# A change to a kernel

A Trainium2 kernel in raw Bass. Each change is traced through the code before it is run; then its result is given, and at the end why.

## The inputs

From the reference program:

~~~python
D_MODEL = 2048
BATCH = 1
SEQ = 256
DEPTH = 1
GRID_W = 64
CTX_LEN = 256
MIX_W = D_MODEL
GDN_W = MIX_W // 2
HYENA_W = MIX_W - GDN_W
GDN_HEADS = 8
GDN_HEAD_DIM = GDN_W // GDN_HEADS
GDN_CONV = 5
GDN_CHUNK = 64
HYENA_CONV = 3
HYENA_EMB = 33
HYENA_FILTER_W = 64
HYENA_DECAY_TARGET = 1e-2
HYENA_FAST_PCT = 0.3
HYENA_SLOW_PCT = 1.5
D_FF = ((8 * D_MODEL // 3 + 255) // 256) * 256
EPS = 1e-6
COL_K = 0
COL_V = COL_K + GDN_W
COL_Q = COL_V + GDN_W
COL_BETA = COL_Q + GDN_W
COL_Z = COL_BETA + 4 * GDN_HEADS
COL_HY = COL_Z + GDN_W
IN_COLS = COL_HY + 3 * HYENA_W
kernel_name = "hybrid_gdn_hyena_prefix_dit_block"
~~~

The reference program's inputs, by name, type and shape:

~~~text
x: float32 [1, 256, 2048]
c: float32 [1, 2048]
ctx: float32 [1, 256, 2048]
c_ctx: float32 [2048]
w_mod: float32 [1, 2048, 12288]
b_mod: float32 [1, 12288]
norm_pre_mix: float32 [1, 2048]
norm_post_mix: float32 [1, 2048]
norm_pre_ffn: float32 [1, 2048]
norm_post_ffn: float32 [1, 2048]
w_in: float32 [1, 2048, 7200]
conv_qkv: float32 [1, 5, 3072]
a_log: float32 [1, 2, 8]
dt_bias: float32 [1, 2, 8]
gdn_norm: float32 [1, 128]
conv_hy: float32 [1, 3, 3072]
conv_hy_b: float32 [1, 3072]
filt_w1: float32 [1, 33, 64]
filt_b1: float32 [1, 64]
filt_freq1: float32 [1, 64]
filt_w2: float32 [1, 64, 64]
filt_b2: float32 [1, 64]
filt_freq2: float32 [1, 64]
filt_w3: float32 [1, 64, 64]
filt_b3: float32 [1, 64]
filt_freq3: float32 [1, 64]
filt_w4: float32 [1, 64, 2048]
hyena_bias: float32 [1, 1024]
w_out: float32 [1, 2048, 2048]
w_gate: float32 [1, 2048, 5632]
w_up: float32 [1, 2048, 5632]
w_down: float32 [1, 5632, 2048]
~~~

## The kernel

This version passes the check below. Parts that the changes do not touch are left out, as marked.

~~~python
from contextlib import ExitStack
import numpy as np
import concourse.bass as bass
from concourse import mybir
F32 = mybir.dt.float32
F32R = mybir.dt.float32r
BF16 = mybir.dt.bfloat16
I32 = mybir.dt.int32
ALU = mybir.AluOpType
ACT = mybir.ActivationFunctionType
P = 128
D = 2048
KT_N = D // P
SEQ = 256
TOK = 512
CH = 128
NCHUNK = TOK // CH
HEADS = 8
# ... lines 19 to 30 left out
ORDER = ((2, 3, 0, 1), (3, 2, 1, 0))
# ... lines 32 to 40 left out
class Stream:
# ... lines 42 to 51 left out
    def tile(self, p, i, j):
        return p.base + p.n * i + j
    def gap(self, slots, t):
        return next((t - u for u in range(t - 1, -1, -1) if slots[u] == slots[t]), None)
    def free(self, slots, p, i, j):
# ... lines 57 to 60 left out
        return None if g is None else self.tile(p, i, j) - g + 1
# ... lines 62 to 69 left out
    def refill(self, p, i, j):
        if isinstance(i, int):
            t = self.tile(p, i, j)
            return [self.at(u) for u in range(t + 1, min(t + 4, self.total)) if self.release[u] == t]
        found = None
        for n in range(p.iters if p.joined else p.iters - 1):
            t = self.tile(p, n, j)
            ahead = [u - t for u in range(t + 1, min(t + 4, self.total)) if self.release[u] == t]
            if found is None:
                found = ahead
            if found != ahead:
                raise ValueError(f"{p.name}: tile {j} is followed by {found} and {ahead}")
        return [(p, i + (j + a) // p.n, (j + a) % p.n) for a in found]
    def landed(self, p, i, j):
        s = p.raw[j]
        before = sum(1 for t in range(p.base) if self.raw[t] == s)
# ... lines 86 to 103 left out
    C, S = np.cos(t * w), np.sin(t * w)
# ... lines 105 to 118 left out
def build(nc, A, out):
    ctx = ExitStack()
    with ctx:
# ... lines 122 to 140 left out
        modc = at("mod", 128, [P, 2, 96])
        bmod = at("bmod", 128.75, [P, 96])
        taps = at("taps", 129.125, [P, HEADS, 15])
        hytaps = at("hytaps", 129.625, [P, HEADS, 9])
        hybias = at("hy_biases", 129.90625, [P, HEADS, 3])
        small = at("small", 130, [P, 64])
        cvec = at("c_vec", 130.5, [P, 3, 2 * KT_N])
        hv = [at(f"head_vectors{u}", kb, [P, 7 * NCHUNK * 2]) for u, kb in enumerate((131, 205.0625))]
# ... lines 149 to 167 left out
        qT = at("q_T", G0_, [P, 2, P])
# ... lines 169 to 171 left out
        ktok, vtok, kT, qe = ([at(f"{n}{u}", G0_ + 14 + 8 * u + 2 * q, [P, NCHUNK, P]) for u in range(2)]
                              for q, n in enumerate(("k_tok", "v_tok", "k_T", "qe")))
        bZ = [at(f"Z{d}", G0_ + 30 + 2 * d, [P, NCHUNK, P]) for d in range(2)]
# ... lines 175 to 183 left out
        xc = at("xc", 156, [P, KT_N, TOK])
        xsq = [at(f"x_sq{u}", kb, [P, 4, TOK]) for u, kb in enumerate((188, 148))]
        rr = at("rms", 192, [P, 3, TOK])
        rows = at("mod_rows", 198, [P, TOK])
        cpad = at("c_padded", 201.0625, [P, KT_N, 32])
        sel = at("row_select", 203.0625, [P, 2])
        gw = at("w_gates", 120, [P, KT_N, 2, 16])
        gw_raw = at("w_gates_raw", 96, [P, KT_N, 4, 32])
# ... lines 192 to 198 stand in the diff
        mtile_o = [at(f"w_mod_tile_o{s}", 188 + 8 * s, [P, TILE]) for s in range(2)]
        macc_d = at("w_mod_sum_d", 22, [P, 512])
        mpiece_d = [at(f"w_mod_piece_d{s}", 24 + 2 * s, [P, 512]) for s in range(4)]
        gb = at("gate_rows", 158.0625, [P, 2, TOK])
        filt = at("filt", 8, [P, 2, 2 * HY_CH])
# ... lines 204 to 212 left out
        kri = at("k_re_im", 32, [P, KT_N, TOK])[:, :, SEQ:]
# ... lines 214 to 232 left out
        uh = at("ff_up", 122, [P, 2, SEQ])
# ... lines 234 to 240 left out
        G = [ctx.enter_context(nc.psum_tensor(f"g{i}", [P, 512], F32)) for i in range(6)]
        O = [ctx.enter_context(nc.psum_tensor(f"o{i}", [P, 512], F32)) for i in range(2)]
        H0, Hf = Phase("head0", 3, 1, [2, 1, 0], [0, 3, 0]), Phase("heads_first", 6, 1, [1, 0] * 3, [1, 0] * 3)
        H = Phase("heads", 12, 3, [1, 0] * 6, [1, 0] * 6, joined=True)
        HT = Phase("heads_tail", 11, 1, [1, 0] * 5 + [1], [1, 0] * 5 + [1])
# ... lines 246 to 249 left out
        DN = Phase("down", 44, 1, split=[1, 0] * 22, loads=[2 if q in (2, 5, 8) else 1 for q in range(DN_TILES)] * 4)
        st = Stream([H0, Hf, H, HT, W0, W, Fa0, Fa, Fb, DN])
        st.plan()
        N_CONST, N_HEAD_CONST = 2, 6
# ... lines 254 to 261 left out
        DNK = 11
        kri_d = nc.dram_tensor("k_re_im_spilled", (P, KT_N, SEQ), F32, kind="Internal").ap()
        landed = [sem(f"raw_landed{s}") for s in range(RAW_SLOTS)]
        hi_ready, lo_ready, w_used = sem("w_hi_ready"), sem("w_lo_ready"), sem("w_tile_used")
        head_consts_in = sem("head_consts_in")
        c_in, consts_in, res_in, stored = sem("c_in"), sem("consts_in"), sem("res_in"), sem("stored")
        x_in = [sem(f"x_in{j}") for j in range(4)]
        cs_ready, cs_act, xsq_done, xsum_done, xn_done = sem("c_ready"), sem("c_act"), sem("x_squared"), sem("x_summed"), sem("x_normed")
        xsq_used, xsum_rows = sem("x_sq_used"), sem("x_sum_rows")
        mod_landed = [sem(f"mod_landed{s}") for s in range(len(mraw))]
        lev_in, rates_in, rates_pe, win_ready = sem("lev_in"), sem("window_rates_in"), sem("window_rates_spread"), sem("window_ready")
        mod_used, rows_out, rows_t, mod_cols = sem("mod_tile_used"), sem("mod_rows_out"), sem("mod_rows_t"), sem("mod_cols")
# ... lines 274 to 278 left out
        gates_act, gates_dve, gates_t = sem("gates_act"), sem("gates_dve"), sem("gates_pe")
        gw_in, gw_packed, gparts, gparts_out, gsum = sem("gate_weights_in"), sem("gate_weights_packed"), sem("gate_parts"), sem("gate_parts_out"), sem("gates_summed")
        evac, taps_done, tanh_st, silu_done = sem("head_tile_out"), sem("conv_taps_done"), sem("conv_tanh"), sem("silu_done")
# ... lines 282 to 333 left out
        def tile_number(p, i, j):
            return st.tile(p, i, j)
# ... lines 336 to 354 left out
        BETA, HALF_BETA, EG, NEG_BETA_EG, E_REM, E_LAST, BETA_GAP = range(7)
        X, Y, Z, F, OO = G[0], G[1], G[2], (G[3], G[4]), G[5]
# ... lines 357 to 377 left out
        def split_hi(e, p, i, j):
            e.wait_ge(landed[p.raw[j]], st.landed(p, i, j))
            e.copy(whi[p.split[j]][:], raw[p.raw[j]][:]).then_inc(hi_ready, 1)
        def split_lo(e, p, i, j):
            e.wait_ge(hi_ready, st.tile(p, i, j) + 1)
            e.tensor_tensor(wlo[p.split[j]][:], raw[p.raw[j]][:], whi[p.split[j]][:].bitcast(F32),
                            ALU.subtract).then_inc(lo_ready, 1)
        def refill(e, split, p, i, j):
            e.wait_ge(w_used, st.tile(p, i, j) + 1)
            for u in st.refill(p, i, j):
                split(e, *u)
# ... lines 389 to 534 left out
        def uh_pe(pe, h, taps):
            pe.wait_ge(taps_done, taps)
# ... lines 537 to 541 left out
        def head_piece(pe, p, i, j, kind, k0, k1):
# ... lines 543 to 553 left out
            if k1 == KT_N:
                last.then_inc(w_used, 1)
# ... lines 556 to 608 left out
        def first_out_piece(pe, j, q):
# ... lines 610 to 620 left out
            if q == 3:
                last.then_inc(w_used, 1)
        def gates_pe(pe, slot):
            if slot == 1:
                pe.wait_ge(gates_dve, 2)
                for c in range(NCHUNK):
                    last = pe.transpose(G[0][:, c * 64:c * 64 + 48], gb[0:48, 0, c * P:(c + 1) * P], IDN[0:48, 0:48])
                last.then_inc(gates_t, 1)
            elif slot == 3:
                pe.wait_ge(gates_dve, 3)
                for d in range(2):
                    pe.matmul(G[1][:, d * 32:(d + 1) * 32], TRI[d], gt[:, :, 8 * d:8 * d + 8], start=True, stop=True)
                pe.matmul(G[2][:, 0:64], ONES, gt[:, :, :], start=True, stop=True).then_inc(gates_t, 1)
        def head_pe(pe, p, i, j0, g, u):
            def pr(n):
                t, q = (n // 8, n % 8) if n < 16 else (2 + (n - 16) // 4, (n - 16) % 4)
                w = 2 if n < 16 else 4
                head_piece(pe, p, i, j0 + t, HEAD_TILES[t], w * q, w * q + w)
            def inv(step):
                inverse_pe(pe, g, u, step)
            def scan(step):
                if not (isinstance(g, int) and g == 0):
                    scan_pe_(pe, g - 1, 1 - u, step)
            def uh():
                if not (isinstance(g, int) and g == 0):
                    uh_pe(pe, g - 1, taps_count(g - 1, 5))
            def mod():
                mod_column_sum(pe, 16 * g + 16, [macc_h], F[1])
            def late_row():
# ... lines 650 to 664 stand in the diff
                if n < 44:
                    head_piece(pe, HT, 0, n // 4, TAIL_TILES[n // 4], 4 * (n % 4), 4 * (n % 4) + 4)
                else:
                    first_out_piece(pe, n // 4 - 11, n % 4)
            def inv(step):
                inverse_pe(pe, g, u, step)
            def scan(step):
                scan_pe_(pe, g - 1, 1 - u, step)
            def scan2(step):
                scan_pe_(pe, g, u, step)
            def uh():
                uh_pe(pe, g - 1, taps_count(g - 1, 5))
# ... lines 677 to 682 left out
            uh(); pr(0); scan("z0"); pr(1); scan("s0"); inv("tok"); scan("k1"); pr(2); scan("z1"); inv("dec"); scan("s1")
            pr(3); scan("k2"); inv("dT"); pr(4); scan("z2"); pr(5); scan("s2"); pr(6); scan("k3"); inv("kT"); inv("qT"); pr(7)
            inv("kk"); scan("o2"); scan("z3"); pr(8); pr(9); inv("u"); scan("o3"); pr(10); inv("Y1"); pr(11); pr(12)
            inv("UT1"); pr(13); inv("DN2"); inv("Y2"); scan("tr"); pr(14); inv("UT2"); pr(15); inv("DN3"); inv("Y3")
            pr(16); inv("UT3"); pr(17); inv("DN4"); inv("Y4"); pr(18); inv("UT4"); pr(19); inv("DN5"); inv("Y5"); pr(20)
            inv("UT5"); pr(21); inv("DN6"); inv("Y6"); uh2(); pr(22); inv("UT6"); pr(23); hu(0); scan2("z0"); pr(24); scan2("s0"); hu(1)
            scan2("k1"); hu(2); scan2("z1"); pr(25); scan2("s1"); pr(26); hb(0); pr(27); scan2("k2"); pr(28); hu(3); pr(29)
# ... lines 690 to 693 left out
        def _(pe):
            def chunk(m, *between):
                for j in range(4):
                    t = 4 * m + j
                    s = MOD_SLOT[t]
                    pe.wait_ge(mod_landed[s], 16 * MOD_SLOT[:t + 1].count(s))
                    if j == 0 and m >= 2:
                        pe.wait_ge(rows_out, m - 1)
                    if t == 28:
                        pe.wait_ge(fl_act, 11)
                    for kk in range(4):
                        last = pe.matmul(mod_bank(m)[32 * kk:32 * kk + 32, :], cpad[:, 4 * j + kk],
                                         mraw[s][:, kk * 512:(kk + 1) * 512], start=(j == 0), stop=(j == 3))
                    last.then_inc(mod_used, 1)
                    if j == 0 and m:
                        rows_to_columns(m - 1)
                    if j < len(between):
                        between[j]()
# ... lines 712 to 718 left out
            def gates_part(i):
                if i == 0:
                    pe.wait_ge(gw_packed, 1)
                pe.wait_ge(h_hi, 4 * i + 4)
                for g in range(4):
                    last = pe.matmul(G[2][32 * g:32 * g + 32, :], gw[:, 4 * i + g].rearrange("p a r -> p (a r)"), xc[:, 4 * i + g], start=(i == 0), stop=(i == 3))
                last.then_inc(gparts, 1)
            def gates_sum():
                pe.wait_ge(gparts_out, 1)
                pe.matmul(G[2][0:64, :], gsel[:].rearrange("p a q r -> p (a q r)"), rr[:, 2], start=True, stop=True).then_inc(gsum, 1)
# ... lines 729 to 733 left out
            def squares_sum():
                pe.wait_ge(xsum_rows, 1)
                pe.matmul(G[2][:, :], ONES, rr[:, 2], start=True, stop=True).then_inc(xsum_done, 1)
# ... lines 737 to 749 left out
            def spin(n):
                for _ in range(n):
                    pe.matmul(G[5][:, :], ONES, sqt[:, 0:4 * P], start=True, stop=True)
# ... lines 753 to 757 left out
            def spectra(n0, n1):
                for n in range(n0, n1):
                    spectrum(n)
            def k_part(k0, k1):
                head_piece(pe, H0, 0, 0, "k", k0, k1)
            def v_part(k0, k1):
                head_piece(pe, H0, 0, 1, "v", k0, k1)
            def q_part(k0, k1):
                head_piece(pe, H0, 0, 2, "q", k0, k1)
            pe.wait_ge(c_in, 32)
            rates()
            mlp(0)
            mlp(1)
            pe.wait_ge(cs_ready, 1)
            chunk(0, lambda: (squares(0), squares(1), mlp(2)), lambda: (squares(2), spin(2), taps_(0, 3)),
                  lambda: (squares(3), squares_sum(), taps_(3, 8)))
# ... lines 774 to 794 stand in the diff
            first_chunk(3)
            q_part(12, KT_N)
            head_pe(pe, Hf, 0, 0, 0, 0)
            for i in range(H.iters):
                head_pe(pe, H, i, 0, 2 * i + 1, 1)
                head_pe(pe, H, i, 6, 2 * i + 2, 0)
            tail_pe(pe)
            def out_tile(j):
                pe.wait_ge(wo_free, j + 3)
                mm_term(pe, O[j % 2][:, :SEQ], W, 0, j, lambda k: mh[:, k], lambda k: ml[:, k], 0, 3 * KT_N).then_inc(w_used, 1)
# ... lines 805 to 831 left out
            def ff_tiles(p, i, m0, j0=0):
                for j in range(j0, 4):
                    b = (O[0], O[1], G[2], G[3])[j]
                    pe.wait_ge(hi_ready, st.tile(p, i, j) + 1)
# ... lines 836 to 838 left out
                    pe.wait_ge(lo_ready, st.tile(p, i, j) + 1)
                    for k in range(KT_N):
                        last = mm_lower(pe, b, p.split[j], k, h2h[:, k], k == KT_N - 1)
                    last.then_inc(w_used, 1)
            tile_ready(pe, Fa0, 0, 1)
            pe.wait_ge(ff_act, 1)
            for k in range(KT_N):
                pe.wait_ge(h2_lo, k + 1)
                for j in range(2):
                    last = mm_pair(pe, O[j], Fa0.split[j], k, h2[:, k], h2h[:, k], k == 0, k == KT_N - 1)
                    if k == KT_N - 1:
                        last.then_inc(w_used, 1)
# ... lines 851 to 855 left out
            for i in range(DN.iters):
                for j in range(DN.n):
# ... lines 858 to 872 left out
                    last.then_inc(w_used, 1)
# ... lines 874 to 883 left out
        def inverse_act(act, h, u, step):
# ... lines 885 to 891 left out
            elif step == "be":
                w_iv(act, h - 1, "A")
                for c in range(NCHUNK):
                    last = act.activation(bBeta[:, c], TRI[1], ACT.Identity, scale=hvv[u][:, BETA_GAP, c, 0:1],
                                          bias=hvv[u][:, BETA, c, 1:2])
# ... lines 897 to 934 left out
        def scan_act_(act, h, u, step):
# ... lines 936 to 942 left out
            for d in BOTH:
                w_sp(act, d, h, f"z{n}")
                if n < 3:
                    act.activation(vs[d][:], F[d][:, at_chunk(0)], ACT.Copy,
                                   scale=hvv[u][:, E_REM, ORDER[d][n], d:d + 1]).then_inc(scan_act[d], 1)
                if n >= 2:
                    act.copy(vt[d][:, 1], F[d][:, at_chunk(0)]).then_inc(scan_act[d], 1)
        def uh_act(act, h):
            act.wait_ge(uh_t, h + 1)
            act.copy(utok[:, :, bass.ds(h * P, P)], OO[:, 2 * P:4 * P].rearrange("p (t n) -> p t n", t=2)).then_inc(uh_out, 1)
# ... lines 953 to 955 left out
        def filter_evac(act, q):
            part, f, n = q // 4, (q // 2) % 2, q % 2
            act.wait_ge(fl_pe, 12 + q)
            act.copy(kri_f[part][:, f, 2 * n:2 * n + 2], G[3 + q % 3][:, :].rearrange("p (c n) -> p c n", c=2)).then_inc(fl_act, 1)
        @block.scalar
        def _(act):
# ... lines 962 to 967 left out
            act.activation(cvec[:, 1], cvec[:, 0], ACT.Tanh, scale=0.5).then_inc(cs_act, 1)
# ... lines 969 to 975 left out
            def rows_evac(m):
                act.wait_ge(mod_used, 4 * m + 4)
                if m:
                    act.wait_ge(rows_t, m)
                act.copy(rows[:], mod_bank(m)[:, :]).then_inc(rows_out, 1)
            def h_part(i):
                act.wait_ge(scal_ready, i + 1)
                for k in range(4 * i, 4 * i + 4):
                    act.activation(xc[:, k, 0:SEQ], xc[:, k, 0:SEQ], ACT.Identity, bias=modc[:, 0, k:k + 1],
                                   scale=scal[:, 0, 0, k:k + 1])
                act.drain()
                for k in range(4 * i, 4 * i + 4):
                    act.wait_ge(hx_ready, k + 1)
                    act.copy(hh[:, k], xc[:, k]).then_inc(h_hi, 1)
# ... lines 990 to 1002 left out
            act.activation(rr[:, 2], G[0][:, :], ACT.Copy, scale=1.0 / 32).then_inc(xsum_rows, 1)
# ... lines 1004 to 1013 left out
            filter_evac(act, 5)
            act.wait_ge(mod_used, 16)
            act.wait_ge(gw_in, 16)
            act.copy(gw[:], gw_raw[:, :, 0:2, 0:16]).then_inc(gw_packed, 1)
            split_hi(act, H0, 0, 0)
            filter_evac(act, 6)
# ... lines 1020 to 1046 stand in the diff
                    act.wait_ge(taps_done, taps_count(h - 1, t - 1))
                else:
                    wait_count(act, taps_done, taps_count(h - 2, 5))
                w_ip(act, h - 1, "tok")
                o, s = O[p.split[j] % 2], 1 if t == 2 else 2
                view = o[:, :s * SEQ].rearrange("p (s n) -> p s n", s=s)
                act.copy(pre[:, 0:s, 2:2 + SEQ], view)
                act.activation(silu[t][:], view, ACT.Copy, scale=middle).then_inc(evac, 1)
            def evac_z(p, i, j, h):
                tile_done(act, p, i, j)
                wait_count(act, zs_done, h)
                act.copy(zbuf[:], O[p.split[j]][:, :SEQ]).then_inc(evac, 1)
            def z_tanh_(p, i, j, h):
                act.wait_ge(evac, tile_number(p, i, j) + 1)
                w_ov(act, h - 1, "mix")
                act.activation(zs[:], zbuf[:], ACT.Tanh, scale=0.5).then_inc(z_tanh, 1)
            def evac_hy(p, i, j, taps_before, dst, middle, bias):
# ... lines 1064 to 1066 left out
                act.copy(pre[:, 0, 2:2 + SEQ], o)
                act.activation(dst, o, ACT.Identity, scale=middle, bias=bias).then_inc(evac, 1)
            def conv_tanh(h, t):
                act.wait_ge(taps_done, taps_count(h - 1, t))
                wait_count(act, silu_done, 3 * h + t)
                n = silu[t].shape[1]
                act.activation(th[:, 0:n], silu[t][:], ACT.Tanh, scale=0.5).then_inc(tanh_st, 1)
            def gates_act2():
                act.wait_ge(gates_dve, 4)
                act.activation(tabs[:, 4:6], tabs[:, 4:6], ACT.Exp)
# ... lines 1077 to 1093 stand in the diff
            def head_act(p, i, j0, g, u):
                def re(t):
                    refill(act, split_hi, p, i, j0 + t)
                def rp():
                    if not (isinstance(g, int) and g == 0):
                        act.wait_ge(w_used, st.tile(p, i, j0))
                        split_hi(act, p, i, j0 + 1)
                def mc():
                    act.drain()
                    act.copy(mct[:].unsqueeze(1), taps[:, bass.ds(g + 1, 1), 2:15:5])
                    act.copy(hmct[:, 0:3].unsqueeze(1), hytaps[:, bass.ds(g, 1), 1:9:3])
                    act.copy(hmct[:, 3:6].unsqueeze(1), hybias[:, bass.ds(g, 1), :])
                    act.drain()
                def ev(t):
                    if t < 3:
                        evac_qkv(p, i, j0 + t, g + 1, t, mct[:, t:t + 1])
# ... lines 1110 to 1123 left out
                def inv(step):
                    inverse_act(act, g, u, step)
                def scan(step):
                    if not (isinstance(g, int) and g == 0):
                        scan_act_(act, g - 1, 1 - u, step)
# ... lines 1129 to 1132 left out
            def tail_act():
# ... lines 1134 to 1155 left out
                def inv(step):
                    inverse_act(act, g, u, step)
                def scan(step):
                    scan_act_(act, g - 1, 1 - u, step)
                def scan2(step):
                    scan_act_(act, g, u, step)
                def mh_(h0, h1):
                    w_ov(act, h1 - 1, "mix")
                    tile_done(act, HT, 0, HT.n - 1)
                    act.copy(mh[:, h0:h1], mixf[:, h0:h1]).then_inc(mix_hi, 1)
                def yh(c):
                    tile_done(act, HT, 0, HT.n - 1)
                    act.wait_ge(hy_y, c + 1)
                    act.copy(mh[:, 8 + 2 * c:10 + 2 * c], x0[:, 2 * c:2 * c + 2]).then_inc(y_hi, 1)
                act.wait_ge(w_used, st.tile(HT, 0, 0))
# ... lines 1171 to 1193 left out
            def root_guess(summed, sums):
                act.wait_ge(summed, KT_N)
                act.activation(r2[:, 0], sums[:, :SEQ], ACT.Ln, bias=small[:, 9:10], scale=1.0 / D).then_inc(r_ln, 1)
                act.drain()
                act.activation(r2[:, 0], r2[:, 0], ACT.Exp, scale=-0.5).then_inc(r_exp, 1)
# ... lines 1199 to 1211 left out
            def res_squares(k0, k1):
                act.wait_ge(post1, k1)
                if k1 > 8:
                    act.wait_ge(s2_sum, k1 - 8)
                act.activation(xsq2[:, k0 % 8:(k1 - 1) % 8 + 1], xres[:, k0:k1], ACT.Square).then_inc(s2_sq, 1)
# ... lines 1217 to 1275 left out
        mulv, addv, subv = ALU.mult, ALU.add, ALU.subtract
# ... lines 1277 to 1452 left out
        def _(v):
# ... lines 1454 to 1469 left out
            def mod_columns(m):
                c0 = 4 * (m // 2) + 16 * (m % 2)
                v.wait_ge(rows_t, m + 1)
                v.tensor_reduce(modc[:, :, c0:c0 + 4], G[1][:, :].rearrange("p (b g r) -> p r b g", b=4, g=4)[:, 0:2],
                                mybir.AxisListType.X, addv).then_inc(mod_cols, 1)
# ... lines 1475 to 1477 left out
            def h_scales(i):
# ... lines 1479 to 1484 left out
                for k in range(4 * i, 4 * i + 4):
                    v.tensor_scalar(xc[:, k, SEQ:TOK], xc[:, k, SEQ:TOK], scal[:, 1, 0, k:k + 1], modc[:, 1, k:k + 1],
                                    mulv, addv).then_inc(hx_ready, 1)
# ... lines 1488 to 1499 left out
            v.tensor_scalar(rr[:, 1], G[2][:, :], 1.0 / D, EPS, mulv, addv)
            v.drain()
            newton(v, rr[:, 0], rr[:, 1], rr[:, 2])
            mod_columns(1)
            def x_normed(k0, k1):
                for k in range(k0, k1):
                    last = v.tensor_tensor(xc[:, k], xc[:, k], rr[:, 0], mulv)
# ... lines 1507 to 1510 left out
            mod_columns(2)
            h_rest(0)
            x_normed(8, KT_N).then_inc(xn_done, 1)
            mod_columns(3)
            h_scales(1)
# ... lines 1516 to 1524 stand in the diff
            h_scales(3)
            h_rest(3)
            v.drain()
# ... lines 1528 to 1538 stand in the diff
            def conv_qkv(p, i, j, t, taps_):
                v.wait_ge(evac, tile_number(p, i, j) + 1)
                n = silu[t].shape[1]
                conv(v, silu[t][:], pre[:, 0:n], lambda q: taps_[:, 5 * t + q:5 * t + q + 1], KW).then_inc(taps_done, 1)
            def conv_hy(p, i, j, dst, tap, first=None):
                v.wait_ge(evac, tile_number(p, i, j) + 1)
                last = conv(v, dst, pre[:, 0, 1:3 + SEQ], tap, HW_)
                if first is not None:
# ... lines 1547 to 1549 left out
            def conv_silu(h, t):
                v.wait_ge(tanh_st, 3 * h + (t + 1))
                n = silu[t].shape[1]
                v.scalar_tensor_tensor(out=silu[t][:], in0=th[:, 0:n], scalar=1.0, in1=silu[t][:],
                                       op0=addv, op1=mulv).then_inc(silu_done, 1)
            def z_silu(h):
                v.wait_ge(z_tanh, h + 1)
                v.scalar_tensor_tensor(out=zs[:], in0=zs[:], scalar=1.0, in1=zbuf[:], op0=addv, op1=mulv).then_inc(zs_done, 1)
            def gates_dve2(slot):
                if slot == 1:
                    v.wait_ge(gates_t, 1)
                    g0 = G[0][:, 0:256].rearrange("p (c n) -> p c n", c=NCHUNK)
                    v.tensor_copy(gt[:], g0[:, :, 32:48]).then_inc(gates_dve, 1)
                    v.tensor_copy(tabs[:, BETA], g0[:, :, 0:16])
                elif slot == 3:
                    v.tensor_copy(gtr[:, 0], gt[:])
                    v.drain()
                    v.tensor_tensor(gtr[:, 1], gt[:], gtr[:, 0].bitcast(F32), subv)
                    v.wait_ge(gates_t, 2)
                    v.tensor_copy(tabs[:, EG].rearrange("p c (d h) -> p d c h", d=2),
                                  G[1][:, 0:64].rearrange("p (d c h) -> p d c h", d=2, c=NCHUNK))
                    v.drain()
                    gl = G[2][:, 0:64].rearrange("p (c n) -> p c n", c=NCHUNK)
                    v.tensor_tensor(tabs[:, E_REM], gl, tabs[:, EG], subv)
                    v.tensor_copy(tabs[:, E_LAST], gl).then_inc(gates_dve, 1)
                elif slot == 5:
                    v.wait_ge(gates_act, 2)
                    v.scalar_tensor_tensor(out=tabs[:, NEG_BETA_EG], in0=tabs[:, NEG_BETA_EG], scalar=-1.0, in1=tabs[:, BETA],
                                           op0=mulv, op1=mulv)
                    v.tensor_scalar(tabs[:, HALF_BETA], tabs[:, BETA], 0.5, None, mulv)
# ... lines 1580 to 1598 stand in the diff
                    refill(v, split_lo, p, i, j0 + t)
                def rp():
                    if not (isinstance(g, int) and g == 0):
                        v.wait_ge(w_used, st.tile(p, i, j0))
                        split_lo(v, p, i, j0 + 1)
                def cc():
                    v.drain()
                    v.tensor_copy(ct[:].unsqueeze(1), taps[:, bass.ds(g + 1, 1), :])
                    v.tensor_copy(hct[:, 0:9].unsqueeze(1), hytaps[:, bass.ds(g, 1), :])
                    v.drain()
                def cv(t):
                    if t < 3:
                        conv_qkv(p, i, j0 + t, t, ct)
                    elif t == 4:
                        conv_hy(p, i, j0 + t, cx1[:], lambda q: hct[:, q:q + 1])
                    else:
                        conv_hy(p, i, j0 + t, cvh[:], lambda q: hct[:, 3 + q:4 + q], cx1[:])
                def sm(t):
                    conv_silu(g + 1, t)
                def zm():
                    z_silu(g)
                def at_():
                    attention_dve(v, g)
                def inv(step):
                    inverse_dve(v, g, u, step)
                def scan(step):
                    if not (isinstance(g, int) and g == 0):
                        scan_dve_(v, g - 1, 1 - u, step)
                def pc(k0, k1):
                    head_pieces(v, 0 if p is Hf else i + 1 - u, u, k0, k1)
                def mod():
                    modulation(v, g + 5, 1, g + 1, F[1])
# ... lines 1631 to 1644 stand in the diff
                def re(t):
                    refill(v, split_lo, HT, 0, t)
                def cv(t):
                    if t == 1:
                        conv_hy(HT, 0, t, cx1[:], lambda q: hytaps[:, g, q:q + 1])
                    elif t == 2:
                        conv_hy(HT, 0, t, cvh[:], lambda q: hytaps[:, g, 3 + q:4 + q], cx1[:])
                    else:
                        conv_hy(HT, 0, t, x0[:, t - 3], lambda q: hytaps[:, t - 3, 6 + q:7 + q])
                def zm():
                    z_silu(g)
                def at_():
                    attention_dve(v, g)
                def inv(step):
                    inverse_dve(v, g, u, step)
                def scan(step):
                    scan_dve_(v, g - 1, 1 - u, step)
# ... lines 1662 to 1675 left out
                def hy(c):
                    v.drain()
                    v.wait_ge(hy_b, c + 1)
                    v.tensor_tensor(x0[:, 2 * c:2 * c + 2], chunks_of(Z, 2), x0[:, 2 * c:2 * c + 2], mulv).then_inc(hy_y, 1)
# ... lines 1680 to 1686 left out
                v.wait_ge(w_used, st.tile(HT, 0, 0))
# ... lines 1688 to 1711 left out
            def split_half(s):
                p, i, j = third_ff
                v.wait_ge(hi_ready, st.tile(p, i, j) + 1)
# ... lines 1715 to 1737 left out
            for k in range(KT_N):
                v.scalar_tensor_tensor(out=xres[:, k], in0=ot[:, k], scalar=scal2[:, 0, k:k + 1], in1=xres[:, k],
                                       op0=mulv, op1=addv).then_inc(post1, 1)
# ... lines 1741 to 1743 left out
            def h2_rms(k0, k1):
                v.wait_ge(h2_s, k0 // 4 + 1)
                v.tensor_tensor(h2f[:, k0:k1], h2f[:, k0:k1], mid(r2[:, 0], k1 - k0), mulv).then_inc(h2_f, k1 - k0)
            def h2_rest(k0, k1):
                for k in range(k0, k1):
                    v.wait_ge(h2_hi, k + 1)
                    v.scalar_tensor_tensor(out=h2l[:, k], in0=h2f[:, k], scalar=modc[:, 0, 48 + k:49 + k],
                                           in1=h2h[:, k].bitcast(F32), op0=addv, op1=subv).then_inc(h2_lo, 1)
# ... lines 1752 to 1762 left out
            def ff_dve(p, i, m0, lo, l0):
                for u in range(2):
# ... lines 1765 to 1767 left out
                    v.tensor_tensor(gs[:, u], gate[:, :SEQ], gs[:, u], addv).then_inc(ff_gate, 1)
# ... lines 1769 to 1810 left out
            for m, b in enumerate(TURN_BANKS):
                v.wait_ge(dn_t, m + 1)
                for k in (2 * m, 2 * m + 1):
                    v.scalar_tensor_tensor(out=res[:, k], in0=b[:, (k % 2) * SEQ:(k % 2 + 1) * SEQ], scalar=scal2[:, 2, k:k + 1],
                                           in1=xres[:, k], op0=mulv, op1=addv).then_inc(fin, 1)
        @block.gpsimd
        def _(g):
# ... lines 1818 to 1829 left out
            g.dma_start(bmod[:], A["b_mod_t"]).then_inc(consts_in, 16)
            g.wait_ge(fl_dve, 11)
            g.memset(filt[0:1, 0, HY_CH:], 0.0).then_inc(filt_zero, 1)
            g.wait_ge(mod_used, 16)
            g.dma_start(small[32:48, 0:1], A["a_log_t"]).then_inc(head_consts_in, 16)
            g.dma_start(small[32:48, 1:2], A["dt_bias_t"]).then_inc(head_consts_in, 16)
            g.dma_start(taps[:], A["conv_qkv_t"]).then_inc(head_consts_in, 16)
            g.dma_start(hytaps[:], A["conv_hy_t"]).then_inc(head_consts_in, 16)
            g.dma_start(hybias[:], A["conv_hy_b_t"]).then_inc(head_consts_in, 16)
            g.dma_start(small[:, 2:3], A["gdn_norm_t"]).then_inc(head_consts_in, 16)
            g.wait_ge(mod_used, 32)
            for j in range(4):
                if j < 3:
                    g.wait_ge(h_lo, (8, 12, KT_N)[j])
                    g.wait_ge(gparts, (2, 3, 4)[j])
# ... lines 1845 to 1849 left out
            g.wait_ge(w_used, st.tile(H0, 0, 1) + 1)
# ... lines 1851 to 1868 left out
        def _(sp):
            def load(p, i, j):
                n = st.free(st.raw, p, i, j)
                if n is not None:
                    sp.wait_ge(lo_ready, n)
                if p is DN:
# ... lines 1875 to 1878 left out
                    while k0 < 4 * q + 4:
                        k1 = min(4 * q + 4, k0 // DNK * DNK + DNK)
# ... lines 1881 to 1887 left out
                sp.dma_start(raw[p.raw[j]][:], a[step * i + first[j]]).then_inc(landed[p.raw[j]], 16)
            def stream(p):
                if p.iters <= 2:
                    for i in range(p.iters):
                        for j in range(p.n):
                            if p is HT and j == 4:
                                sp.wait_ge(macc_used, HEADS - 1)
                                sp.dma_start(dft[:], A["c_dft"]).then_inc(dft_in, 16)
                                tile_done(sp, H, 2, 7)
                                sp.wait_ge(kri_out, 32)
                                sp.dma_start(kri, kri_d).then_inc(kri_in, 16)
                            if p is W and j == 2:
                                sp.wait_ge(hy_b, 4)
                            if p is Fa0 and j == 2:
                                tile_done(sp, HT, 0, HT.n - 1)
                                sp.wait_ge(hy_p, 8)
                                sp.dma_start(xres[:], A["xres_t"]).then_inc(res_in, 16)
                            load(p, i, j)
                else:
                    with sp.Fori(0, p.iters) as i:
                        for j in range(p.n):
                            load(p, i, j)
            def mod_load(t):
                s = MOD_SLOT[t]
                before = [u for u in range(t) if MOD_SLOT[u] == s]
                if before:
                    sp.wait_ge(mod_used, before[-1] + 1)
# ... lines 1915 to 1921 stand in the diff
                    sp.wait_ge(lo_ready, 2)
                sp.dma_start(mraw[s][:], A["w_mod_t"][4 * (t // 8) + 16 * (t // 4 % 2) + t % 4]).then_inc(mod_landed[s], 16)
            sp.dma_start(cvec[:, 0], A["c_t"]).then_inc(c_in, 16)
            sp.dma_start(sqt[:], A["c_sq"]).then_inc(c_in, 16)
            sp.wait_ge(c_in, 32)
            sp.wait_ge(filt_in, 16 * 3)
            def x_load(j):
                sp.dma_start(xc[:, 4 * j:4 * j + 4], A["xc_t"][:, 4 * j:4 * j + 4]).then_inc(x_in[j], 16)
            x_load(0)
            x_load(1)
            for t in range(32):
                mod_load(t)
                if t < 2:
                    x_load(t + 2)
                if t == 15:
                    sp.wait_ge(mod_used, 10)
                    sp.dma_start(gw_raw[:].rearrange("p k a r -> p (k a r)"), A["w_gates_t"][0]).then_inc(gw_in, 16)
# ... lines 1939 to 1949 stand in the diff
            for p in (Hf, H, HT, W0):
                stream(p)
            stream(W)
            j = W.n - 1
            sp.wait_ge(landed[W.raw[j]], st.landed(W, 0, j))
            for p in (Fa0, Fa, Fb, DN):
                stream(p)
            for m in range(KT_N):
                sp.wait_ge(fin, m + 1)
                sp.dma_start(out[m], res[:, m]).then_inc(stored, 16)
            sp.wait_ge(stored, 16 * KT_N)
# ... lines 1961 to 2020 left out
~~~

## The check

Each version is built for the chip and then run in the instruction-level simulator with its race detector on. The run must end, and the outputs must be finite and agree with the reference within bounds. A version can fail by a data race, a semaphore race, a deadlock, NaN or inf, wrong values, a read of memory that it has not written, or a refusal by the build. The simulator fills memory that was never written with NaN and refuses most reads of bytes that still belong to an earlier tile.

## Change 1, to the kernel above

~~~diff
--- before.py
+++ after.py
@@ -192,7 +192,7 @@
         gsel = at("gate_select", 200, [P, 2, 2, 16])
         mraw = [at(f"w_mod_raw{s}", kb, [P, TILE]) for s, kb in enumerate((88, 104, 96, 112, 64, 72, 140, 188, 24, 148))]
         mraw_h = [at(f"w_mod_raw_h{j}", kb, [P, TILE]) for j, kb in enumerate((164, 172, 180, 148))]
-        MOD_SLOT = [0, 1, 2, 3, 4, 5, 6, 0, 1, 2, 3, 4, 5, 9, 6, 0, 4, 5, 6, 4, 5, 7, 8, 6, 4, 8, 6, 4, 8, 5, 4, 6]
+        MOD_SLOT = [0, 1, 2, 3, 4, 5, 6, 0, 1, 2, 3, 4, 5, 9, 6, 0, 4, 5, 6, 4, 3, 2, 8, 6, 4, 3, 2, 8, 6, 5, 3, 2]
         macc_h = at("w_mod_sum_h", 80, [P, 512])
         mpiece_h = [at(f"w_mod_piece_h{s}", 82 + 2 * s, [P, 512]) for s in range(3)]
         macc_o = at("w_mod_sum_o", 148, [P, 4, 512])
@@ -650,15 +650,22 @@
                 if p is Hf:
                     pe.wait_ge(rows_out, 9)
                     for b in range(4):
-                        last = pe.matmul(F[1][:, b * 2:(b + 1) * 2], rows[:, b * P:(b + 1) * P], sel[:], start=True, stop=True)
+                        last = pe.matmul(F[0][:, b * 2:(b + 1) * 2], rows[:, b * P:(b + 1) * P], sel[:], start=True, stop=True)
                     last.then_inc(rows_t, 1)
-            pr(0); pr(1); pr(2); pr(3); late_row(); scan("z0"); inv("tok"); scan("s0"); uh(); pr(4); scan("k1"); pr(5); inv("dec")
-            scan("z1"); pr(6); scan("s1"); inv("dT"); pr(7); pr(8); scan("k2"); inv("kT"); inv("qT"); pr(9); inv("kk")
+            if p is Hf:
+                pr(0); pr(1); gates_pe(pe, 1); pr(2); pr(3); gates_pe(pe, 3); pr(4); pr(5); inv("tok"); pr(6); inv("dec"); pr(7)
+            else:
+                pr(0); pr(1); pr(2); pr(3); scan("z0"); inv("tok"); scan("s0"); uh(); pr(4); scan("k1"); pr(5); inv("dec")
+                scan("z1"); pr(6); scan("s1")
+            inv("dT")
+            if p is not Hf:
+                pr(7)
+            pr(8); scan("k2"); inv("kT"); inv("qT"); pr(9); inv("kk")
             scan("z2"); pr(10); scan("s2"); pr(11); scan("o2"); inv("u"); pr(12); scan("k3"); pr(13); inv("Y1"); pr(14)
             inv("UT1"); scan("z3"); pr(15); scan("o3"); inv("DN2"); inv("Y2"); pr(16); inv("UT2"); pr(17); pr(18); pr(19)
             inv("DN3"); inv("Y3"); pr(20); pr(21); inv("UT3"); pr(22); pr(23); inv("DN4"); inv("Y4"); pr(24); pr(25)
             inv("UT4"); pr(26); pr(27); inv("DN5"); inv("Y5"); pr(28); inv("UT5"); pr(29); pr(30); inv("DN6"); inv("Y6")
-            pr(31); scan("tr"); mod(); inv("UT6")
+            pr(31); scan("tr"); late_row(); mod(); inv("UT6")
         def tail_pe(pe):
             g, u = HEADS - 1, 1
             def pr(n):
@@ -774,21 +781,19 @@
             chunk(1)
             chunk(2, lambda: spectra(0, 2), lambda: spectra(2, 3), lambda: spectra(3, 5), lambda: spectra(5, 7))
             chunk(3, lambda: spectra(7, 8), lambda: spectra(8, 10), lambda: spectra(10, 11), lambda: spectra(11, 13))
-            chunk(4, lambda: spectra(13, 15), lambda: spectra(15, 16), lambda: gates_part(0))
-            chunk(5, lambda: k_part(0, 2), lambda: k_part(2, 4), lambda: gates_part(1))
-            chunk(6, lambda: k_part(4, 6), lambda: k_part(6, 8), lambda: v_part(0, 2), lambda: gates_part(2))
-            chunk(7, lambda: k_part(8, 10), lambda: k_part(10, 12), lambda: v_part(2, 4))
+            chunk(4, lambda: spectra(13, 15), lambda: spectra(15, 16), lambda: gates_part(0), lambda: k_part(0, 2))
+            chunk(5, lambda: k_part(2, 4), lambda: k_part(4, 6), lambda: gates_part(1), lambda: k_part(6, 8))
+            chunk(6, lambda: v_part(0, 2), lambda: v_part(2, 4), lambda: spin(1), lambda: v_part(4, 6))
+            chunk(7, lambda: v_part(6, 8), lambda: gates_part(2), lambda: k_part(8, 10))
             rows_to_columns(7)
-            v_part(4, 12)
+            v_part(8, 12)
+            k_part(10, KT_N)
             gates_part(3)
-            k_part(12, KT_N)
+            v_part(12, KT_N)
             gates_sum()
-            v_part(12, KT_N)
             first_chunk(0)
-            gates_pe(pe, 1)
             q_part(0, 4)
             first_chunk(1)
-            gates_pe(pe, 3)
             q_part(4, 8)
             first_chunk(2)
             q_part(8, 12)
@@ -1020,27 +1025,25 @@
             filter_evac(act, 7)
             h_part(1)
             rows_evac(4)
+            act.wait_ge(xn_done, 1)
+            split_hi(act, H0, 0, 1)
             rows_evac(5)
-            act.wait_ge(mod_used, 22)
-            split_hi(act, H0, 0, 1)
             h_part(2)
             rows_evac(6)
             rows_evac(7)
             h_part(3)
-            act.wait_ge(gparts, 4)
-            act.copy(rr[:, 2], G[2][:, :]).then_inc(gparts_out, 1)
-            act.wait_ge(gsum, 1)
-            act.wait_ge(gates_dve, 1)
-            act.wait_ge(head_consts_in, 16 * N_HEAD_CONST)
-            act.activation(gb[0:16, 0], G[2][0:16, :TOK], ACT.Tanh, scale=0.5)
-            act.activation(gb[32:48, 0], G[2][32:48, :TOK], ACT.Identity, bias=small[32:48, 1:2])
-            act.activation(small[32:48, 4:5], small[32:48, 0:1], ACT.Exp)
-            act.drain()
-            act.activation(gb[32:48, 1], gb[32:48, 0], ACT.Abs)
-            act.drain()
-            act.activation(gb[32:48, 1], gb[32:48, 1], ACT.Exp, scale=-1.0)
-            act.drain()
-            act.activation(gb[32:48, 1], gb[32:48, 1], ACT.Ln, bias=1.0).then_inc(gates_act, 1)
+            def gates_functions():
+                act.wait_ge(gsum, 1)
+                act.wait_ge(gates_dve, 1)
+                act.activation(gb[0:16, 0], G[2][0:16, :TOK], ACT.Tanh, scale=0.5)
+                act.activation(gb[32:48, 0], G[2][32:48, :TOK], ACT.Identity, bias=small[32:48, 1:2])
+                act.activation(small[32:48, 4:5], small[32:48, 0:1], ACT.Exp)
+                act.drain()
+                act.activation(gb[32:48, 1], gb[32:48, 0], ACT.Abs)
+                act.drain()
+                act.activation(gb[32:48, 1], gb[32:48, 1], ACT.Exp, scale=-1.0)
+                act.drain()
+                act.activation(gb[32:48, 1], gb[32:48, 1], ACT.Ln, bias=1.0).then_inc(gates_act, 1)
             def evac_qkv(p, i, j, h, t, middle):
                 tile_done(act, p, i, j)
                 if t:
@@ -1077,17 +1080,20 @@
                 act.activation(tabs[:, 3], tabs[:, 2], ACT.Exp)
                 act.activation(tabs[:, 2], tabs[:, 2], ACT.Exp).then_inc(gates_act, 1)
             def first_act():
-                act.wait_ge(w_used, st.tile(H0, 0, 0) + 1)
+                act.wait_ge(head_consts_in, 16 * N_HEAD_CONST)
+                evac_qkv(H0, 0, 0, 0, 0, taps[:, 0, 2:3])
                 split_hi(act, H0, 0, 2)
-                for t in range(3):
-                    if t == 1:
-                        split_hi(act, Hf, 0, 0)
-                    elif t == 2:
-                        refill(act, split_hi, H0, 0, t)
-                    evac_qkv(H0, 0, t, 0, t, taps[:, 0, 5 * t + 2:5 * t + 3])
-                    conv_tanh(0, t)
-                    if t == 0:
-                        gates_act2()
+                act.wait_ge(gparts, 4)
+                act.copy(rr[:, 2], G[2][:, :]).then_inc(gparts_out, 1)
+                conv_tanh(0, 0)
+                evac_qkv(H0, 0, 1, 0, 1, taps[:, 0, 7:8])
+                split_hi(act, Hf, 0, 0)
+                gates_functions()
+                conv_tanh(0, 1)
+                evac_qkv(H0, 0, 2, 0, 2, taps[:, 0, 12:13])
+                refill(act, split_hi, H0, 0, 2)
+                gates_act2()
+                conv_tanh(0, 2)
                 act.wait_ge(rows_t, 8)
                 act.wait_ge(first_used, 4)
                 act.copy(rows[:], G[5][:, :]).then_inc(rows_out, 1)
@@ -1516,9 +1522,9 @@
             split_lo(v, H0, 0, 0)
             h_rest(1)
             mod_columns(4)
+            split_lo(v, H0, 0, 1)
             mod_columns(5)
             h_scales(2)
-            split_lo(v, H0, 0, 1)
             h_rest(2)
             mod_columns(6)
             mod_columns(7)
@@ -1528,11 +1534,12 @@
             v.memset(gb[0:48], 0.0).then_inc(gates_dve, 1)
             v.wait_ge(head_consts_in, 16 * N_HEAD_CONST)
             v.tensor_scalar(small[:, 3:4], small[:, 2:3], 0.5, None, mulv)
-            v.wait_ge(gates_act, 1)
-            v.tensor_scalar(gb[0:16, 0], gb[0:16, 0], 0.5, 0.5, mulv, addv)
-            v.scalar_tensor_tensor(out=gb[32:48, 1], in0=gb[32:48, 0], scalar=0.0, in1=gb[32:48, 1], op0=ALU.max, op1=addv)
-            v.drain()
-            v.tensor_scalar(gb[32:48, 0], gb[32:48, 1], small[32:48, 4:5], -1.0, mulv, mulv).then_inc(gates_dve, 1)
+            def gate_rows():
+                v.wait_ge(gates_act, 1)
+                v.tensor_scalar(gb[0:16, 0], gb[0:16, 0], 0.5, 0.5, mulv, addv)
+                v.scalar_tensor_tensor(out=gb[32:48, 1], in0=gb[32:48, 0], scalar=0.0, in1=gb[32:48, 1], op0=ALU.max, op1=addv)
+                v.drain()
+                v.tensor_scalar(gb[32:48, 0], gb[32:48, 1], small[32:48, 4:5], -1.0, mulv, mulv).then_inc(gates_dve, 1)
             v.memset(pre[:, :, 0:2], 0.0)
             v.memset(pre[:, :, 2 + SEQ:4 + SEQ], 0.0)
             v.drain()
@@ -1580,19 +1587,20 @@
                     v.tensor_tensor(tabs[:, BETA_GAP, :, 0:HEADS], tabs[:, BETA, :, 0:HEADS], tabs[:, BETA, :, HEADS:], subv)
                     v.memset(tabs[:, BETA_GAP, :, HEADS:], 0.0)
             def first_dve():
+                conv_qkv(H0, 0, 0, 0, taps[:, 0])
                 split_lo(v, H0, 0, 2)
+                conv_silu(0, 0)
+                conv_qkv(H0, 0, 1, 1, taps[:, 0])
+                split_lo(v, Hf, 0, 0)
+                gate_rows()
+                conv_silu(0, 1)
                 gates_dve2(1)
-                for t in range(3):
-                    if t == 1:
-                        split_lo(v, Hf, 0, 0)
-                    elif t == 2:
-                        refill(v, split_lo, H0, 0, t)
-                    conv_qkv(H0, 0, t, t, taps[:, 0])
-                    if t == 0:
-                        gates_dve2(3)
-                    conv_silu(0, t)
-                    if t == 0:
-                        gates_dve2(5)
+                conv_qkv(H0, 0, 2, 2, taps[:, 0])
+                gates_dve2(3)
+                refill(v, split_lo, H0, 0, 2)
+                conv_silu(0, 2)
+                gates_dve2(5)
+                v.drain()
                 v.wait_ge(lev_in, 16)
             def head_dve(p, i, j0, g, u):
                 def re(t):
@@ -1631,14 +1639,14 @@
                 def late_row():
                     if p is Hf:
                         v.wait_ge(rows_t, 9)
-                        v.tensor_tensor(modc[:, 0, 48:52], F[1][:, 0:8:2], bmod[:, 48:52], addv)
-                inv("hv"); pc(0, 1); scan("v0"); pc(1, 3); late_row(); rp(); scan("S0"); pc(3, 4); scan("v1"); pc(4, 5); scan("w1"); pc(5, 6)
+                        v.tensor_tensor(modc[:, 0, 48:52], F[0][:, 0:8:2], bmod[:, 48:52], addv)
+                inv("hv"); pc(0, 1); scan("v0"); pc(1, 3); rp(); scan("S0"); pc(3, 4); scan("v1"); pc(4, 5); scan("w1"); pc(5, 6)
                 inv("nr"); scan("S1"); pc(6, 7); inv("kt"); inv("bb"); scan("v2"); pc(7, 9); scan("w2"); cc(); pc(9, 10); inv("A")
                 scan("v3"); inv("U0"); pc(10, 11); inv("D1"); inv("ag"); scan("S2"); inv("M1"); pc(11, 12); inv("DT1"); scan("w3")
                 cv(0); inv("M2"); inv("DT2"); re(0); inv("D2"); scan("nb"); inv("M3"); inv("DT3"); re(1); at_(); inv("D3")
                 inv("M4"); cv(1); inv("DT4"); re(2); cv(2); inv("D4"); sm(0); pc(12, 13); inv("M5"); inv("DT5"); re(3); pc(13, 14)
                 inv("D5"); sm(1); inv("M6"); pc(14, 15); inv("DT6"); pc(15, 16); cv(4); re(4); inv("D6"); sm(2); scan("mix")
-                cv(5); mod(); zm(); inv("Z")
+                cv(5); late_row(); mod(); zm(); inv("Z")
                 v.drain()
             def tail_dve():
                 g, u = HEADS - 1, 1
@@ -1915,7 +1923,7 @@
                 if t == 13:
                     sp.wait_ge(xsq_used, 4)
                 elif t == 21:
-                    sp.wait_ge(xn_done, 1)
+                    sp.wait_ge(gw_packed, 1)
                 elif t == 22:
                     sp.wait_ge(fl_act, 11)
                 elif t == 29:
@@ -1939,11 +1947,12 @@
                 elif t == 17:
                     sp.wait_ge(fl_dve, 11)
                     load(H0, 0, 0)
-                elif t == 23:
-                    sp.wait_ge(mod_used, 21)
+                elif t == 21:
+                    sp.wait_ge(mod_used, 18)
                     load(H0, 0, 1)
-            sp.wait_ge(mod_used, 31)
+            sp.wait_ge(mod_used, 25)
             load(H0, 0, 2)
+            sp.wait_ge(mod_used, 30)
             sp.wait_ge(fl_act, 11)
             for part in range(2):
                 sp.dma_start(kri_d[:, 8 * part:8 * part + 8], kri_f[part][:].rearrange("p f c n -> p (f c) n")).then_inc(kri_out, 16)
~~~

### Trace

1. Diff in order.
- `MOD_SLOT`: tiles 20, 21, 25, 26, 27, 28, 30, 31 change slot. Slots 2 (96 KB) and 3 (112 KB) are reused, slot 7 (188 KB) is dropped.
- `head_pe`: `late_row` moves to the end and targets `F[0]` (`G[3]`). `gates_pe` 1 and 3 enter the Hf pass.
- PE main: k pieces start in chunk 4, v pieces in chunk 6, gates parts move, `spin(1)` is added, k now finishes before `gates_part(3)`.
- ACT: `split_hi(H0,0,1)` waits on `xn_done`. Gate functions become `gates_functions`, called inside `first_act`.
- DVE: `split_lo(H0,0,1)` moves earlier, `gate_rows` is deferred, `first_dve` is unrolled, `late_row` moves.
- SP: tile 21 waits `gw_packed`. H0 tile 1 loads at t=21 after `mod_used` 18; H0 tile 2 after `mod_used` 25, then a wait for 30.

2. Slots. Each tile is 8 KB. Slot 3 holds tiles 3, 10, 20, 25, 30; slot 2 holds 2, 9, 21, 26, 31. `mod_load` waits `before[-1] + 1`: tile 20 waits 11, tile 25 waits 21, tile 30 waits 26, tile 21 waits 10, tile 26 waits 22, tile 31 waits 27. PE's landed target for tile 31 is 16*5=80, which matches five loads.

3. Does tile 21 overwrite `gw_raw`? `gw_raw` is 16*4*32*4 = 8192 bytes at 96, exactly slot 2. It is loaded at t=15 after `mod_used` 10 (tile 9 consumed), and read by `act.copy(gw[:], ...)`, which posts `gw_packed`. Tile 21 waits for that. `gw` at 120 ends at 122, and slot 3 ends at 120, so there is no overlap. ACT needs only `mod_used` 16 and `gw_in` there, both available before t=21.

4. Raw slots of H0. Their addresses are left out. The old waits 21 and 31 and the new waits 18 and 25 fit slots 5 (72) and 4 (64): slot 5 has tile 17 last before the load, slot 4 has tile 24 last of all. Tile 29 returns to slot 5, and the unchanged `sp.wait_ge(lo_ready, 2)` fits as its guard. The wait for 30 covers tile 29 before Hf loads.

5. The split of tile 1. The old `mod_used` 22 covered tile 21 in slot 7 at 188. That tile has gone. What else lives at 188-196? `xsq[0]` and `rr[:, 0:2]` (192-196). `rr[:, 0]` is read by `x_normed`, whose last instruction posts `xn_done`; ACT waits for it. `rr[:, 2]` is 196-198, outside. The addresses of `whi[3]` and `wlo[3]` are not printed; the reading is consistent.

6. Waiting chain. ACT `split_hi(H0,0,1)` needs the load at t=21, which needs `mod_used` 18 and nothing from later ACT work. Chunk 5 needs rows 4 out, produced before that split. Chunk 6 j=0 runs `rows_to_columns(5)`, needing `rows_evac(5)`: after the split and `mod_used` 24. `v_part(0, 2)` then needs `lo_ready` 2, which DVE makes after `mod_columns(4)`. `k_part(4, 6)` in chunk 5 needs the halves of `h_part(1)` and `h_rest(1)`, neither of which waits on chunk 5. No cycle.

7. PSUM at the earlier k pieces. `k_part(0, 2)` now runs at chunk 4 j=3, before `rows_evac(4)`. Does `mod_bank(4)` equal k's O bank? The bodies of `mod_bank` and the waits of `head_piece` are left out, so this cannot be decided. The v pieces at chunk 6 j=0 come after `rows_to_columns(5)`, so chunk 5's bank should already be evacuated.

8. `spin(1)` writes `G[5]` in chunk 6. `filter_evac(5)` reads `G[5]`, but ACT runs it ahead of `rows_evac(5)`, which precedes this point. Chunks 2 and 3 ran spectra, evacuated through `G[3]` to `G[5]`, while mod banks were open, so those chunks' mod bank is unlikely to be `G[5]`. `sqt` has an unprinted address; whether it is still intact is not shown.

9. Order of `w_used`. PE issues `k_part(10, KT_N)` before `v_part(12, KT_N)`: k posts 1, v posts 2, and q later 3. Matmuls complete in program order according to the Trainium skill's TensorE page, so `tile_done` for k is sound. The removed explicit `w_used` wait before `split_hi(H0,0,2)` is replaced by `evac_qkv(H0, 0, 0, ...)`. On DVE, `conv_qkv` waits for that evac before `split_lo(H0,0,2)`.

10. Does k's evac overwrite `xc` while `gates_part(3)` reads it? `pre` and `silu` addresses are unprinted. `mraw_h` takes 164-188 from this window on (180-188 only after `gates_part(3)`), so a placement over `xc[12:16]` (180-188) would already clash with first-chunk tiles. The suspicion finds no support.

11. The gates chain.
- ACT: `gparts` 4, copy to `rr[:, 2]`, then PE `gates_sum`, which precedes `first_chunk(0)`.
- `gates_functions` waits `gsum` and `gates_dve` 1; DVE's memset posts 1, and `head_consts_in` was waited at the start of `first_act`.
- `gate_rows` posts 2. PE `gates_pe(1)` waits 2, DVE slot 1 posts 3, `gates_pe(3)` waits 3, slot 3 posts 4, `gates_act2` waits 4, and slot 5 waits `gates_act` 2.
- q finishes before `head_pe(Hf)`, so `evac_qkv(H0,0,2)` can proceed. `pr(0)` to `pr(3)` touch only Hf tile 0, split by ACT and DVE before the gate work. No cycle.

12. Banks of the gates. `G[2]` is read by `gates_functions` before `gates_dve` 2, and PE overwrites it only after 3. `gates_t` outputs in `G[0]` to `G[2]` are read before `conv_silu(0, 2)`. `inv("tok")` needs the silu tiles, so it should follow. `gt` is written in slot 1 and read in slot 3 with `conv_qkv` between.

13. The late row. PE waits `rows_out` 9 at the end of Hf and writes `G[3]`; Hf runs no scan, and `mod()` uses `F[1]`. DVE reads `F[0]` before `mod(); zm(); inv("Z")`, and the next head's scan needs products later in DVE's order. The old position also kept `inv` steps behind ACT's copy of `G[5]`; now only step bodies, which are left out, decide whether an inverse step writes `OO` early. The printed uses of `OO` are in `uh`, skipped in Hf.

14. The Hf sequence issues `pr(0)` to `pr(7)` once, then `pr(8)` as before; other passes still issue `pr(7)` after `inv("dT")`. No piece is lost or repeated.

15. Weighing. Every printed count and reuse closes. The riskiest new access is tile 21 over `gw_raw`, closed by `sp.wait_ge(gw_packed, 1)`. Open residues are k's bank against `mod_bank(4)` and `G[5]` against ACT's row copy; either would appear as a data race. The forecast is a pass.

Verdict before the run: it passes the check (chance of passing: 66 in 100).

### Result

The version passed the check. It also gave the right result on a Trainium2 chip.

## Why change 1 passed

A near version failed with a data race:

~~~text
RaceCondition: Single-core race (core 0)
READ(tabs_64) without proper synchronization with prior op WRITE(tabs_64) which is DVE instruction #165, but this READ is only synchronized with DVE instructions through #162.
Prior Instruction I-10198 : DVE TensorScalarPtr wait:S[gates_act]>=2 out=[dt.float32@tabs_64_set+192:[[448, 128], [1, 64]]] in=[dt.float32@tabs_64_set+192:[[448, 128], [1, 64]], -1, dt.float32@tabs_64_set:[[448, 128], [1, 64]]] op0=AluOpType.mult reverse0=False op1=AluOpType.mult reverse1=False apply_transpose=False is_tensor_scalar_addr=False is_scalar_tensor_tensor=True is_tensor_tensor_scan=False negate_second_output=False 
[cut]
~~~

From that version to this one:

~~~diff
--- before.py
+++ after.py
@@ -1601,4 +1601,5 @@
                 conv_silu(0, 2)
                 gates_dve2(5)
+                v.drain()
                 v.wait_ge(lev_in, 16)
             def head_dve(p, i, j0, g, u):
~~~

The place where this change could most easily break is the end of `first_dve`. `gates_dve2(5)` writes `tabs`, and the head's opening step `inv("hv")` likely reads it. In the kernel before the change, `gates_dve2(5)` ran at t == 0. The convs of tiles 1 and 2 followed, and `conv_silu` waited on `tanh_st`, which ACT raises only after the later `taps_done`. That wait came back through later DVE work and so covered the `tabs` writes. The change moves `gates_dve2(5)` behind `conv_silu(0, 2)`, so no such round trip remains. `v.wait_ge(lev_in, 16)` waits for a load and orders none of the `tabs` writes.

The added `v.drain()` closes the gap. Without it, the near version's message names the write: `tabs_64_set+192`, where 192 = 3 * 64 is `NEG_BETA_EG`, with `wait:S[gates_act]>=2`. That is DVE #165, while the reader was synchronized only through #162. The message as printed does not name the reader's instruction.

The deciding rule is in the message and in the Trainium skill's VectorE page: program order and the automatic per-op flush do not make a same-engine read-after-write safe. The skill's PSUM page says that an explicit drain waits until the engine is fully idle. The chip run of this version was right; the near version on a chip is not run.

The trace in hindsight. The forecast was right. The tracing of semaphores in steps 6 and 11 carried it, and those counts hold: `gates_dve` goes 1, 2, 3, 4 and `gates_act` 1, 2. Step 1 says only that `first_dve` is unrolled and omits the new `v.drain()`. Step 12 checks `gt` but not `tabs`, so the one line that the near run shows to be needed was never tested, and step 15 names tile 21 over `gw_raw` instead. Steps 4, 5, 7, 8, 10, 12 and 13 rest partly on left-out lines or inference. The pass settles for the checker the doubts about k's bank against `mod_bank(4)`, and about `G[5]` against the row copy.

To carry over. When a block of VectorE writes is moved to the end of a routine, check whether the work that used to follow it held the wait that ordered those writes before the next same-engine read, and look for a drain or semaphore in the new place.
